# A change to a kernel

A Trainium2 kernel in Tile. Each change is traced through the code before it is run; then its result is given, and at the end why.

## The inputs

From the reference program:

~~~python
D_MODEL = 2048
BATCH = 1
SEQ = 256
DEPTH = 1
MLA_HEADS = 8
Q_LORA = 512
KV_LORA = 512
QK_NOPE = 128
QK_ROPE = 64
V_DIM = 128
ROPE_THETA = 10000.0
Q_BLOCK = 128
DIL_HEADS = 8
DIL_DIM = 128
DIL_PATTERNS = ((128, 1), (512, 4), (2048, 16))
DIL_BLOCK = 64
N_BRANCH = 2
D_FF = -(-8 * D_MODEL // (3 * 256)) * 256
RMS_EPS = 1e-6
NEG_INF = -1e30
D_IN = Q_LORA + KV_LORA + QK_ROPE + 3 * DIL_HEADS * DIL_DIM + N_BRANCH * D_MODEL
kernel_name = "hybrid_mla_dilated_gated_encoder"
_drawn_inputs = setup_inputs
def setup_inputs(seed: int = 0) -> dict:
    key = jax.random.key(seed)
    ks = jax.random.split(key, 22)
    def dense(k, fan_in, fan_out):
        return jax.random.normal(k, (DEPTH, fan_in, fan_out), jnp.float32) * fan_in ** -0.5
    def gain(k, n):
        return 1.0 + 0.05 * jax.random.normal(k, (DEPTH, n), jnp.float32)
    return {
        "x": jax.random.normal(ks[0], (BATCH, SEQ, D_MODEL), jnp.float32),
        "g_mix": gain(ks[1], D_MODEL),
        "w_in": dense(ks[2], D_MODEL, D_IN),
        "b_gate": 0.02 * jax.random.normal(ks[3], (DEPTH, N_BRANCH * D_MODEL), jnp.float32),
        "g_cq": gain(ks[4], Q_LORA),
        "w_uq": dense(ks[5], Q_LORA, MLA_HEADS * (QK_NOPE + QK_ROPE)),
        "g_ckv": gain(ks[6], KV_LORA),
        "w_ukv": dense(ks[7], KV_LORA, MLA_HEADS * (QK_NOPE + V_DIM)),
        "g_q_nope": gain(ks[8], QK_NOPE),
        "g_q_rope": gain(ks[9], QK_ROPE),
        "g_k_nope": gain(ks[10], QK_NOPE),
        "g_k_rope": gain(ks[11], QK_ROPE),
        "g_q_dil": gain(ks[12], DIL_DIM),
        "g_k_dil": gain(ks[13], DIL_DIM),
        "w_o_mla": dense(ks[14], MLA_HEADS * V_DIM, D_MODEL),
        "w_o_dil": dense(ks[15], DIL_HEADS * DIL_DIM, D_MODEL),
        "w_o": dense(ks[16], D_MODEL, D_MODEL),
        "g_ffn": gain(ks[17], D_MODEL),
        "w_gate_up": dense(ks[18], D_MODEL, 2 * D_FF),
        "w_down": dense(ks[19], D_FF, D_MODEL),
    }
def setup_inputs(seed=0):
    import zlib
    import numpy as np
    out = dict(_drawn_inputs(seed))
    spreads = {}
    factors = {'g_mix': 3.71,
     'b_gate': 8.0,
     'g_cq': 8.0,
     'g_ckv': 8.0,
     'g_q_nope': 8.0,
     'g_q_rope': 8.0,
     'g_k_nope': 8.0,
     'g_k_rope': 8.0,
     'g_q_dil': 8.0,
     'g_k_dil': 8.0,
     'g_ffn': 7.393}
    for name, (base, spread) in spreads.items():
        noise = np.random.default_rng([zlib.crc32(name.encode()), seed]).standard_normal(out[name].shape)
        drawn = base * np.exp(spread * noise) if base else spread * noise
        out[name] = __import__('jax').numpy.asarray(drawn.astype(out[name].dtype))
    for name, factor in factors.items():
        out[name] = (out[name] * factor).astype(out[name].dtype)
    return out
~~~

## The kernel

This version passes the check below. Parts that the changes do not touch are left out, as marked.

~~~python
import math
from collections import deque
from contextlib import ExitStack
import numpy as np
import concourse.bass as bass
import concourse.tile as tile
from concourse import mybir
from concourse._compat import with_exitstack
from concourse.masks import make_identity
F32 = mybir.dt.float32
F32R = mybir.dt.float32r
AF = mybir.ActivationFunctionType
ALU = mybir.AluOpType
AX = mybir.AxisListType
PSUM = bass.MemoryType.PSUM
P = 128
S = 256
NT = S // P
DM = 2048
KD = DM // P
QL = 512
KVL = 512
H = 8
NOPE = 128
ROPE = 64
DFF = 5632
EPS = 1e-6
NEG = -1e30
PATTERNS = ((128, 1), (512, 4), (2048, 16))
MLA_SCALE = (NOPE + ROPE) ** -0.5
DIL_SCALE = 128 ** -0.5
OFF_B = QL + KVL
OFF_GATE = OFF_B + ROPE + 3 * H * 128
CK = 2
AHEAD = 3
class Job:
    def __init__(self, gen, after=()):
        self.gen, self.after, self.ready, self.done = gen, tuple(after), 0, False
    def runnable(self, step):
        return not self.done and self.ready <= step and all(a.done for a in self.after)
    def advance(self, step):
        try:
            gap = next(self.gen)
            self.ready = step + gap
        except StopIteration:
            self.done = True
    def finish(self, step):
        for a in self.after:
            a.finish(step)
        while not self.done:
            self.advance(step)
class Group:
    def __init__(self, w, c0, n, ks, lhs, evac, needs=None, sizes=None):
# ... lines 54 to 75 stand in the diff
        return pss.tile([P, 1024], F32, name=name, tag="side")
    def f32(ap):
        return ap.bitcast(F32)
    xd = a["x"][0].rearrange("(t p) d -> p t d", p=P)
    od = out[0].rearrange("(t p) d -> p t d", p=P)
# ... lines 81 to 112 stand in the diff
        n = math.prod(ss.shape[1:])
        v = small(list(ss.shape), name + "_v")
        r = small(list(ss.shape), name)
        nc.gpsimd.tensor_scalar(v, ss, 1.0 / d, EPS, op0=ALU.mult, op1=ALU.add)
        flat = (lambda z: z) if len(ss.shape) == 2 else (lambda z: z.rearrange("p a b -> p (a b)"))
        nc.gpsimd.tensor_tensor(flat(r), flat(v), mhalf[:, :n], op=ALU.pow)
        return r
    def split_evac(hi, lo, ps, scale=None):
        if scale is None:
            nc.scalar.copy(hi, ps)
            nc.vector.tensor_sub(lo, ps, f32(hi))
        else:
            nc.scalar.activation(hi, ps, AF.Copy, scale=scale)
            nc.vector.scalar_tensor_tensor(lo, ps, scale, f32(hi), op0=ALU.mult, op1=ALU.subtract)
    class Act:
        def __init__(self, name, nk):
            self.name, self.nk = name, nk
            self.h, self.l = {}, {}
        def tiles(self, q):
            if q not in self.h:
                self.h[q] = t4([P, 4, S], f"{self.name}h{q}", F32R)
                self.l[q] = t4([P, 4, S], f"{self.name}l{q}", F32R)
            return self.h[q], self.l[q]
        def __call__(self, k):
            return self.h[k // 4][:, k % 4, :], self.l[k // 4][:, k % 4, :]
    def transpose_in(act, k0, nk, src, gname=None):
        ps = side(f"tr_{act.name}{k0}").rearrange("p (k s) -> p k s", s=S)
        for k in range(nk):
            for t in range(NT):
                nc.tensor.transpose(ps[:, k, t * P:(t + 1) * P], src(t, k0 + k), ident)
        h, l = act.tiles(k0 // 4)
        o = k0 % 4
        if gname is None:
            for i in range(0, nk, 2):
                j = min(i + 2, nk)
                split_evac(h[:, o + i:o + j], l[:, o + i:o + j], ps[:, i:j])
        else:
            for k in range(nk):
# ... lines 151 to 170 stand in the diff
    limited = deque()
    lat, cT, latjob = {}, {"cq": Act("cqT", 4), "ckv": Act("ckvT", 4)}, {}
    def evac_lat(which):
        def evac(ps, step):
            xstat.finish(step)
            c = t4([P, NT, 512], which)
            ss = small([P, NT], "ss" + which)
            sq = t4([P, NT, 512], "sq" + which)
# ... lines 179 to 191 stand in the diff
    segs = (("kr", 0, ROPE), ("qd", ROPE, 1024), ("kd", ROPE + 1024, 1024), ("vd", ROPE + 2048, 1024))
# ... lines 193 to 201 stand in the diff
    bdone = {}
    def evac_b(j):
        lo, hi = 448 * j, 448 * (j + 1)
        def evac(ps, step):
            for n, o, w in segs:
                b, e = max(lo, o), min(hi, o + w)
# ... lines 208 to 253 stand in the diff
    gr = small([P, 2, ROPE], "gr")
    rt = small([P, 4, NT, ROPE], "rt")
    tab = {}
    def load_late():
        nc.sync.dma_start(cosd, a["cosd"].rearrange("(t p) d -> p t d", p=P))
        nc.sync.dma_start(sind, a["sind"].rearrange("(t p) d -> p t d", p=P))
        for i, n in enumerate(("g_q_rope", "g_k_rope")):
            src = a[n][0]
# ... lines 262 to 308 stand in the diff
        ss = small([P, NT], "ss_kr")
        sq = small([P, NT, ROPE], "sq_kr")
        for t in range(NT):
# ... lines 312 to 322 stand in the diff
        yield 2
        ps = side("krps").rearrange("p (v s) -> p v s", s=S)
        for v in range(2):
            for t in range(NT):
                nc.tensor.transpose(ps[:, v, t * P:(t + 1) * P], km[:, t, v], ident)
# ... lines 328 to 335 stand in the diff
        nc.tensor.matmul(ps, ah, bl, start=False, stop=False)
# ... lines 337 to 399 stand in the diff
                for t in range(NT):
                    nc.tensor.transpose(ps[:, e, c, t * P:(t + 1) * P], pr[:, 2 * e + t, c * P:(c + 1) * P], ident)
        th, tl = t4([P, 2, 2, S], nm + "th", F32R), t4([P, 2, 2, S], nm + "tl", F32R)
        for e in range(2):
            split_evac(th[:, e], tl[:, e], ps[:, e])
        yield 2
# ... lines 406 to 429 stand in the diff
        b = sp.tile([P, 512], F32, name=f"bias{c}", tag="bias", bufs=2)
        src = a["b_gate"][0]
        nc.sync.dma_start(b, bass.AP(tensor=src.tensor, offset=src.offset + c * 512, ap=[[0, P], [1, 512]]))
        gbias[c] = b
    def gate_evac(ps, c, name):
        z = t4([P, NT, 512], name)
        for t in range(NT):
            nc.vector.scalar_tensor_tensor(z[:, t], ps[:, t], st["x"][:, t:t + 1], gbias[c], op0=ALU.mult, op1=ALU.add)
        return z
    def evac_g0(j):
        def evac(ps, step):
            g0[j] = gate_evac(ps, j, f"g0_{j}")
        return evac
    def evac_ya(j):
        def evac(ps, step):
            nc.scalar.activation(g0[j], g0[j], AF.Sigmoid)
            nc.vector.tensor_mul(g0[j], ps, g0[j])
        return evac
    def evac_g1(j):
        def evac(ps, step):
            tj[j] = gate_evac(ps, 4 + j, f"g1_{j}")
            nc.scalar.activation(tj[j], tj[j], AF.Sigmoid)
        return evac
    def evac_yb(j):
        def evac(ps, step):
            nc.vector.tensor_mul(tj[j], ps, tj[j])
            nc.vector.tensor_add(tj[j], tj[j], g0[j])
            def job():
                transpose_in(mT, 4 * j, 4, lambda t, k: tj[j][:, t, (k % 4) * P:(k % 4 + 1) * P])
                return
                yield
            mjobs[j] = Job(job())
            mjobs[j].ready = step + 2
            jobs.append(mjobs[j])
        return evac
    x1, hT, hjobs, xres = {}, Act("hT", KD), {}, {}
    ss2 = small([P, NT, 4], "ss2")
    def load_xres(j):
        xres[j] = t4([P, NT, 512], f"xres{j}")
        nc.sync.dma_start(xres[j], xd[:, :, j * 512:(j + 1) * 512])
    def evac_wo(j):
        def evac(ps, step):
            x1[j] = t4([P, NT, 512], f"x1_{j}")
            nc.vector.tensor_add(x1[j], ps, xres[j])
            sq = t4([P, NT, 512], f"sq1_{j}")
            for t in range(NT):
                nc.scalar.activation(sq[:, t], x1[j][:, t], AF.Square, accum_out=ss2[:, t, j:j + 1])
            def job():
                transpose_in(hT, 4 * j, 4, lambda t, k: x1[j][:, t, (k % 4) * P:(k % 4 + 1) * P], "g_ffn")
                return
                yield
            hjobs[j] = Job(job())
            hjobs[j].ready = step + 2
            jobs.append(hjobs[j])
            if j == 3:
                s = small([P, NT], "ss2s")
                nc.vector.tensor_reduce(s, ss2, axis=AX.X, op=ALU.add)
                st["2"] = rstd_of(s, DM, "r2")
        return evac
    sg, hidT, djobs = {}, {}, {}
    def evac_gate(half, i):
        def evac(ps, step):
            z = t4([P, NT, 512], f"sg{half}_{i}")
            for t in range(NT):
                nc.scalar.activation(z[:, t], ps[:, t], AF.Silu, scale=st["2"][:, t:t + 1])
            sg[half, i] = z
        return evac
    def evac_up(half, i):
        def evac(ps, step):
            z = sg[half, i]
            for t in range(NT):
                nc.vector.scalar_tensor_tensor(z[:, t], ps[:, t], st["2"][:, t:t + 1], z[:, t], op0=ALU.mult, op1=ALU.mult)
            def job():
                transpose_in(hidT[half], 4 * i, 4, lambda t, k: z[:, t, (k % 4) * P:(k % 4 + 1) * P])
                return
                yield
            djobs[half, i] = Job(job())
            djobs[half, i].ready = step + 2
            jobs.append(djobs[half, i])
        return evac
    def evac_down(half, j):
        def evac(ps, step):
            nc.vector.tensor_add(x1[j], ps, x1[j])
            if half == 1:
                nc.sync.dma_start(od[:, :, j * 512:(j + 1) * 512], x1[j])
        return evac
    groups = []
    need_x = {k: (lambda k=k: [xjobs[k // 2]]) for k in range(KD)}
    def g_in(c0, n, evac, needs=None, sizes=None):
        groups.append(Group(W["w_in"], c0, n, range(KD), xT, evac, needs or need_x, sizes))
    def g_b(j):
        g_in(OFF_B + 448 * j, 448, evac_b(j))
    g_in(0, 512, evac_lat("cq"), sizes=[1, 1, 2, 2, 2, 2, 2, 2, 2])
    g_in(512, 512, evac_lat("ckv"))
# ... lines 524 to 541 stand in the diff
    halves = (range(0, 6), range(6, 11))
    for half, js in enumerate(halves):
        hidT[half] = Act(f"hid{half}", 4 * len(js))
        for i, j in enumerate(js):
            nh = {k: (lambda k=k: [hjobs[k // 4]]) for k in range(KD)}
            groups.append(Group(W["w_gate_up"], 512 * j, 512, range(KD), hT, evac_gate(half, i), nh))
            groups.append(Group(W["w_gate_up"], DFF + 512 * j, 512, range(KD), hT, evac_up(half, i), nh))
        for j in range(4):
            wd = W["w_down"][js[0] * 512:(js[-1] + 1) * 512]
            groups.append(Group(wd, 512 * j, 512, range(4 * len(js)), hidT[half], evac_down(half, j),
                                {k: (lambda k=k, half=half: [djobs[half, k // 4]]) for k in range(4 * len(js))}))
    chunks = []
    for gi, g in enumerate(groups):
        ks, sizes = list(g.ks), list(g.sizes or [])
        while ks:
            n = sizes.pop(0) if sizes else CK
            chunks.append((g, gi, ks[:n], ks[0] == g.ks[0], len(ks) <= n))
            ks = ks[n:]
    wt, parts, gps = {}, {}, {}
    first_chunk = {}
# ... lines 562 to 570 stand in the diff
        src = g.w[ks[0] * P:(ks[-1] + 1) * P, g.c0:g.c0 + g.n]
        nc.sync.dma_start(t, src.rearrange("(k p) n -> p k n", p=P))
        wt[i] = t
    def split(i):
        g, gi, ks, _, _ = chunks[i]
        t = wt.pop(i)
        h = wp.tile([P, len(ks), g.n], F32R, name=f"wh{i}", tag="wh")
        l = wp.tile([P, len(ks), g.n], F32R, name=f"wl{i}", tag="wl")
        nc.scalar.copy(h, t)
        nc.vector.tensor_sub(l, t, f32(h))
        parts[i] = (h, l)
    def needs_of(i):
        g, gi, ks, _, _ = chunks[i]
        return [j for k in ks if k in g.needs for j in g.needs[k]()]
    def products(i):
        g, gi, ks, first, last = chunks[i]
        if first:
            gps[gi] = psm.tile([P, NT, 512], F32, name=f"g{gi}", tag="main")
        ps = gps[gi]
        h, l = parts.pop(i)
        for n, k in enumerate(ks):
            ah, al = g.lhs(k)
            for t in range(NT):
                s = slice(t * P, (t + 1) * P)
                mm3(ps[:, t, :g.n], ah[:, s], al[:, s], h[:, n], l[:, n], first and n == 0, last and n == len(ks) - 1)
        return ps
    names = [g.evac.__qualname__ for g in groups]
    def gidx(fn_name, nth=0):
        return [i for i, n in enumerate(names) if f".{fn_name}." in n][nth]
    def at(gi, fn, ahead=8):
        early.setdefault(max(0, first_chunk[gi] - ahead), []).append(fn)
    at(gidx("evac_b"), load_late)
    def load_tab():
        tab["t"] = t4([P, 2, NT, S], "tab").rearrange("p c t s -> p c (t s)")
        nc.sync.dma_start(tab["t"].rearrange("p c (t s) -> p c t s", t=NT),
                          a["tab"].rearrange("c (t p) s -> p c t s", p=P))
    at(gidx("evac_b", 5), load_tab)
    for j in range(4):
        at(gidx("evac_g0", j), lambda j=j: load_bias(j))
        at(gidx("evac_g1", j), lambda j=j: load_bias(4 + j))
# ... lines 611 to 631 stand in the diff
            fn()
        if i + AHEAD + 1 < n:
            load(i + AHEAD + 1)
        if i + 1 < n and chunks[i][1] == 0:
            for j in needs_of(i + 1):
                j.finish(i)
        for j in needs_of(i):
            j.finish(i)
        if i + AHEAD < n:
            split(i + AHEAD)
        ps = products(i)
        g, gi, _, _, last = chunks[i]
        if last:
            g.evac(ps, i)
            if gi in after_evac:
                after_evac[gi]()
            for nme in ("qd", "kd"):
                if bdone[nme].done and prep[nme] not in jobs and not prep[nme].done and nme not in st:
                    st[nme] = True
                    jobs.append(prep[nme])
        ran = 0
        while jobs and jobs[0].done:
            jobs.popleft()
        for j in list(jobs):
            if ran < 1 and j.runnable(i):
                j.advance(i)
                ran += 1
        while limited and limited[0].done:
            limited.popleft()
        for j in list(limited)[:2]:
            if ran < 1 and j.runnable(i):
                j.advance(i)
                ran += 1
    assert not any(not j.done for j in jobs) and not limited
_INS = ["x", "g_mix", "w_in", "b_gate", "g_cq", "w_uq", "g_ckv", "w_ukv", "g_q_nope", "g_q_rope", "g_k_nope",
        "g_k_rope", "g_q_dil", "g_k_dil", "w_o_mla", "w_o_dil", "w_o", "g_ffn", "w_gate_up", "w_down"]
def _tables():
    f = np.float32
    inv = np.power(f(10000.0), -np.arange(0, ROPE, 2, dtype=f) / f(ROPE)).astype(f)
    ang = np.arange(S, dtype=f)[:, None] * inv[None, :]
    cos, sin = np.cos(ang).astype(f), np.sin(ang).astype(f)
    d = np.abs(np.arange(S)[:, None] - np.arange(S)[None, :])
    count = np.zeros((S, S), np.int64)
    for window, dil in PATTERNS:
        count += (d % dil == 0) & (d // dil <= window // (2 * dil))
    logc = np.where(count > 0, np.log(np.maximum(count, 1).astype(np.float64)), NEG).astype(f)
    return {
        "cosd": np.concatenate([cos, cos], 1),
        "sind": np.concatenate([sin, sin], 1),
        "tab": np.stack([d.astype(f), logc]),
    }
def kernel(**inputs):
    import concourse.bacc as _bacc
# ... lines 685 to 688 left out
    for name, arr in given.items():
        arrays[f"in_{name}_dram"] = arr
        args[name] = nc.dram_tensor(f"in_{name}_dram", arr.shape, mybir.dt.from_np(arr.dtype), kind="ExternalInput").ap()
    out = nc.dram_tensor("out_0_dram", (1, S, DM), F32, kind="ExternalOutput").ap()
# ... lines 693 to 696 left out
~~~

## The check

Each version is built for the chip and then run in the instruction-level simulator with its race detector on. The run must end, and the outputs must be finite and agree with the reference within bounds. A version can fail by a data race, a semaphore race, a deadlock, NaN or inf, wrong values, a read of memory that it has not written, or a refusal by the build. The simulator fills memory that was never written with NaN and refuses most reads of bytes that still belong to an earlier tile. Tile gives a tile its slot at its first write; tiles of one tag take their slots in the order in which the code first writes them, while other ready work may be reordered; a deadlock over slots is found when the kernel is built.

## Change 1, to the kernel above

~~~diff
--- before.py
+++ after.py
@@ -54,22 +54,25 @@
         self.w, self.c0, self.n, self.ks = w, c0, n, ks
         self.lhs, self.evac, self.needs = lhs, evac, needs or {}
         self.sizes = sizes
+class Flag:
+    def __init__(self):
+        self.done = False
+    def finish(self, step):
+        assert self.done
+    def advance(self, step):
+        pass
 @with_exitstack
 def layer_kernel(ctx: ExitStack, tc: tile.TileContext, a: dict, out: bass.AP):
     nc = tc.nc
     cp = ctx.enter_context(tc.tile_pool(name="cp", bufs=1))
     wp = ctx.enter_context(tc.tile_pool(name="wp", bufs=AHEAD + 1))
-    tp = ctx.enter_context(tc.tile_pool(name="tp", bufs=33))
+    tp = ctx.enter_context(tc.tile_pool(name="tp", bufs=35))
     sp = ctx.enter_context(tc.tile_pool(name="sp", bufs=4))
     psm = ctx.enter_context(tc.tile_pool(name="psm", bufs=2, space=PSUM))
     pss = ctx.enter_context(tc.tile_pool(name="pss", bufs=2, space=PSUM))
     ctx.enter_context(tc.manual_schedule())
     def t4(shape, name, dt=F32):
         return tp.tile(shape, dt, name=name, tag="t4")
-    def t2(shape, name, dt=F32):
-        return sp.tile(shape, dt, name=name, tag="t2")
-    def t1(shape, name, dt=F32):
-        return sp.tile(shape, dt, name=name, tag="t1")
     def small(shape, name):
         return cp.tile(shape, F32, name=name)
     def side(name):
@@ -81,32 +84,40 @@
     W = {n: a[n][0] for n in ("w_in", "w_uq", "w_ukv", "w_o_mla", "w_o_dil", "w_o", "w_gate_up", "w_down")}
     ident = small([P, P], "ident")
     make_identity(nc, ident)
-    rows = [("g_mix", KD), ("g_cq", 4), ("g_ckv", 4), ("g_q_nope", 1), ("g_k_nope", 1),
-            ("g_q_dil", 1), ("g_k_dil", 1), ("g_ffn", KD)]
+    mhalf = small([P, 32], "mhalf")
+    nc.gpsimd.memset(mhalf, -0.5)
+    rows = [("g_cq", 4), ("g_ckv", 4), ("g_q_nope", 1), ("g_k_nope", 1), ("g_q_dil", 1), ("g_k_dil", 1), ("g_ffn", KD)]
     nrow = sum(n for _, n in rows)
-    grow = small([nrow, P], "grow")
+    gmix_rows, grow = small([KD, P], "gmix_rows"), small([nrow, P], "grow")
+    gmix, gcol = small([P, KD], "gmix"), small([P, nrow + 2], "gcol")
     gat, r0 = {}, 0
     for name, n in rows:
-        nc.sync.dma_start(grow[r0:r0 + n, :], a[name][0].rearrange("(k p) -> k p", p=P))
         gat[name] = r0
         r0 += n
-    xn = [[t4([P, 1024], f"xn{t}{c}") for c in range(2)] for t in range(NT)]
-    def load_x(c, lo, hi):
-        for t in range(NT):
-            nc.sync.dma_start(xn[t][c][:, lo:hi], xd[:, t, c * 1024 + lo:c * 1024 + hi])
-    load_x(0, 0, 256)
-    gcol = small([P, nrow + 2], "gcol")
-    mhalf = small([P, 32], "mhalf")
-    nc.gpsimd.memset(mhalf, -0.5)
+    def load_rows():
+        for name, n in rows:
+            nc.gpsimd.dma_start(grow[gat[name]:gat[name] + n, :], a[name][0].rearrange("(k p) -> k p", p=P))
+    xn = [t4([P, NT, 512], f"xn{c}") for c in range(4)]
+    def load_x(lo, hi):
+        nc.sync.dma_start(xn[lo // 512][:, :, lo % 512:(hi - 1) % 512 + 1], xd[:, :, lo:hi])
+    nc.gpsimd.dma_start(gmix_rows, a["g_mix"][0].rearrange("(k p) -> k p", p=P))
+    load_x(0, 256)
     pg = side("pg")
-    nc.tensor.transpose(pg[:, :nrow], grow, ident[:nrow, :nrow])
-    nc.scalar.copy(gcol[:, :nrow], pg[:, :nrow])
-    nc.vector.tensor_mul(gcol[:, nrow:nrow + 1], gcol[:, gat["g_q_nope"]:gat["g_q_nope"] + 1],
-                         gcol[:, gat["g_k_nope"]:gat["g_k_nope"] + 1])
-    nc.vector.tensor_mul(gcol[:, nrow + 1:nrow + 2], gcol[:, gat["g_q_dil"]:gat["g_q_dil"] + 1],
-                         gcol[:, gat["g_k_dil"]:gat["g_k_dil"] + 1])
+    nc.tensor.transpose(pg[:, :KD], gmix_rows, ident[:KD, :KD])
+    nc.scalar.copy(gmix, pg[:, :KD])
     gqk_mla, gqk_dil = gcol[:, nrow:nrow + 1], gcol[:, nrow + 1:nrow + 2]
+    def job_gains():
+        pg = side("pg2")
+        nc.tensor.transpose(pg[:, :nrow], grow, ident[:nrow, :nrow])
+        nc.scalar.copy(gcol[:, :nrow], pg[:, :nrow])
+        nc.vector.tensor_mul(gqk_mla, gain("g_q_nope", 0), gain("g_k_nope", 0))
+        nc.vector.tensor_mul(gqk_dil, gain("g_q_dil", 0), gain("g_k_dil", 0))
+        return
+        yield
+    gains = Job(job_gains())
     def gain(name, k):
+        if name == "g_mix":
+            return gmix[:, k:k + 1]
         i = gat[name] + k
         return gcol[:, i:i + 1]
     def rstd_of(ss, d, name):
@@ -151,20 +162,20 @@
                 split_evac(h[:, o + k], l[:, o + k], ps[:, k], gain(gname, k0 + k))
     xT = Act("xT", KD)
     def job_x(k0, nk):
-        transpose_in(xT, k0, nk, lambda t, k: xn[t][k // 8][:, (k % 8) * P:(k % 8 + 1) * P], "g_mix")
+        transpose_in(xT, k0, nk, lambda t, k: xn[k // 4][:, t, (k % 4) * P:(k % 4 + 1) * P], "g_mix")
         return
         yield
     xjobs = [Job(job_x(k, 2)) for k in range(0, KD, 2)]
-    ssx = small([P, NT, 2], "ssx")
+    ssx = small([P, NT, 4], "ssx")
     st = {}
     def job_xstat():
-        for c in range(2):
-            for t in range(NT):
-                sq = t4([P, 1024], f"sqx{t}{c}")
-                nc.scalar.activation(sq, xn[t][c], AF.Square, accum_out=ssx[:, t, c:c + 1])
-                yield 1
+        for c in range(4):
+            sq = t4([P, NT, 512], f"sqx{c}")
+            for t in range(NT):
+                nc.scalar.activation(sq[:, t], xn[c][:, t], AF.Square, accum_out=ssx[:, t, c:c + 1])
+            yield 1
         s2 = small([P, NT], "ssx2")
-        nc.vector.tensor_add(s2, ssx[:, :, 0], ssx[:, :, 1])
+        nc.vector.tensor_reduce(s2, ssx, axis=AX.X, op=ALU.add)
         st["x"] = rstd_of(s2, DM, "rx")
     xstat = Job(job_xstat())
     jobs = deque()
@@ -179,13 +190,15 @@
             for t in range(NT):
                 nc.vector.tensor_scalar_mul(c[:, t], ps[:, t], st["x"][:, t:t + 1])
                 nc.scalar.activation(sq[:, t], c[:, t], AF.Square, accum_out=ss[:, t:t + 1])
+            lat[which] = c
             st[which] = rstd_of(ss, 512, "r" + which)
             def job():
                 for k0 in (0, 2):
                     transpose_in(cT[which], k0, 2, lambda t, k: c[:, t, k * P:(k + 1) * P], "g_" + which)
                     if k0 == 0:
                         yield 1
-            latjob[which] = Job(job())
+            latjob[which] = Job(job(), [gains])
+            latjob[which].ready = step + 3
             jobs.append(latjob[which])
         return evac
     pb = {}
@@ -193,9 +206,10 @@
     def seg_tile(n):
         if n not in pb:
             if n == "kr":
-                z = small([P, NT, ROPE], "kr")
-                pb[n] = [z[:, t] for t in range(NT)]
-                st["kr_tile"] = z
+                st["kr_tile"] = small([P, NT, ROPE], "kr")
+                pb[n] = [st["kr_tile"][:, t] for t in range(NT)]
+            elif n == "vd":
+                pb[n] = [[t4([P, 1024], f"{n}{t}{c}", F32R) for c in "hl"] for t in range(NT)]
             else:
                 pb[n] = [t4([P, 1024], f"{n}{t}") for t in range(NT)]
         return pb[n]
@@ -208,46 +222,37 @@
                 if b < e:
                     dst = seg_tile(n)
                     for t in range(NT):
-                        if (j + t) % 2:
-                            nc.vector.tensor_scalar_mul(dst[t][:, b - o:e - o], ps[:, t, b - lo:e - lo], st["x"][:, t:t + 1])
+                        src, r = ps[:, t, b - lo:e - lo], st["x"][:, t:t + 1]
+                        if n == "vd":
+                            split_evac(dst[t][0][:, b - o:e - o], dst[t][1][:, b - o:e - o], src, r)
                         else:
-                            nc.scalar.activation(dst[t][:, b - o:e - o], ps[:, t, b - lo:e - lo], AF.Copy,
-                                                 scale=st["x"][:, t:t + 1])
+                            nc.scalar.activation(dst[t][:, b - o:e - o], src, AF.Copy, scale=r)
                     if e == o + w:
                         bdone[n].done = True
         return evac
-    class Flag:
-        done = False
-        def finish(self, step):
-            assert self.done
     for n in ("kr", "qd", "kd", "vd"):
         bdone[n] = Flag()
     mla = {}
-    def evac_uq(j):
-        def evac(ps, step):
-            if j == 0:
-                mla["qn"] = [t4([P, H, NOPE], f"qn{t}") for t in range(NT)]
-                mla["qr"] = t4([P, NT, H, ROPE], "qr")
+    def evac_uq(p):
+        def evac(ps, step):
+            mla["qk", p] = t4([P, 2, NT, 2, NOPE], f"qk{p}")
+            mla["r", p] = t4([P, 4, NT, 2, ROPE], f"aux{p}")
             v = ps[:, :, :384].rearrange("p t (h d) -> p t h d", h=2)
             for t in range(NT):
                 r = st["cq"][:, t:t + 1]
-                nc.vector.tensor_scalar_mul(mla["qn"][t][:, 2 * j:2 * j + 2], v[:, t, :, :NOPE], r)
-                nc.scalar.activation(mla["qr"][:, t, 2 * j:2 * j + 2], v[:, t, :, NOPE:], AF.Copy, scale=r)
-            if j == 3:
-                jobs.append(prep["q"])
-        return evac
-    def evac_ukv(j):
-        def evac(ps, step):
-            if j == 0:
-                mla["kn"] = [t4([P, H, NOPE], f"kn{t}") for t in range(NT)]
-                mla["v"] = [t4([P, H, 128], f"v{t}") for t in range(NT)]
+                nc.scalar.activation(mla["qk", p][:, 0, t], v[:, t, :, :NOPE], AF.Copy, scale=r)
+                nc.vector.tensor_scalar_mul(mla["r", p][:, 0, t], v[:, t, :, NOPE:], r)
+        return evac
+    def evac_ukv(p):
+        def evac(ps, step):
+            mla["v", p] = t4([P, 2, NT, 2, 128], f"v{p}", F32R)
             v = ps.rearrange("p t (h d) -> p t h d", h=2)
             for t in range(NT):
                 r = st["ckv"][:, t:t + 1]
-                nc.vector.tensor_scalar_mul(mla["kn"][t][:, 2 * j:2 * j + 2], v[:, t, :, :NOPE], r)
-                nc.scalar.activation(mla["v"][t][:, 2 * j:2 * j + 2], v[:, t, :, NOPE:], AF.Copy, scale=r)
-            if j == 3:
-                jobs.append(prep["k"])
+                nc.scalar.activation(mla["qk", p][:, 1, t], v[:, t, :, :NOPE], AF.Copy, scale=r)
+                split_evac(mla["v", p][:, 0, t], mla["v", p][:, 1, t], v[:, t, :, NOPE:], r)
+            attn["mla", p].ready = step + 1
+            limited.append(attn["mla", p])
         return evac
     cosd = small([P, NT, ROPE], "cosd")
     sind = small([P, NT, ROPE], "sind")
@@ -262,47 +267,14 @@
             nc.sync.dma_start(gr[:, i, :], bass.AP(tensor=src.tensor, offset=src.offset, ap=[[0, P], [1, ROPE]]))
             for m, tb in enumerate((cosd, sind)):
                 nc.vector.tensor_mul(rt[:, 2 * i + m], tb, gr[:, i, None, :].to_broadcast([P, NT, ROPE]))
-    def head_norm(tiles, name, d, ss_done=None):
-        nh = tiles[0].shape[1]
-        ss = small([P, NT, nh], "ss_" + name)
-        for t in range(NT):
-            sq = t4([P, nh, d], f"sq_{name}{t}")
-            nc.scalar.activation(sq, tiles[t], AF.Square)
-            nc.vector.tensor_reduce(ss[:, t], sq, axis=AX.X, op=ALU.add)
-        return ss
-    def scale_heads(tiles, r):
-        for t in range(NT):
-            nh, d = tiles[t].shape[1:]
-            nc.vector.tensor_mul(tiles[t], tiles[t], r[:, t, :, None].to_broadcast([P, nh, d]))
-    def rope(x, nh, i, name):
+    def rope(x, A, B, nh, i):
         c = rt[:, 2 * i, :, None, :].to_broadcast([P, NT, nh, ROPE])
         s = rt[:, 2 * i + 1, :, None, :].to_broadcast([P, NT, nh, ROPE])
-        A = t4([P, NT, nh, ROPE], name + "A")
-        B = t4([P, NT, nh, ROPE], name + "B")
         nc.vector.tensor_mul(A, x, c)
         nc.vector.tensor_mul(B, x, s)
         h = ROPE // 2
         nc.vector.tensor_sub(x[..., :h], A[..., :h], B[..., h:])
         nc.vector.tensor_add(x[..., h:], B[..., :h], A[..., h:])
-    def job_prep_q():
-        ss = head_norm(mla["qn"], "qn", NOPE)
-        yield 1
-        ssr = small([P, NT, H], "ss_qr")
-        sq = t4([P, NT, H, ROPE], "sq_qr")
-        nc.scalar.activation(sq, mla["qr"], AF.Square)
-        nc.vector.tensor_reduce(ssr, sq, axis=AX.X, op=ALU.add)
-        rn = rstd_of(ss, NOPE, "r_qn")
-        rr = rstd_of(ssr, ROPE, "r_qr")
-        yield 2
-        scale_heads(mla["qn"], rn)
-        yield 1
-        nc.vector.tensor_mul(mla["qr"], mla["qr"], rr[:, :, :, None].to_broadcast([P, NT, H, ROPE]))
-        rope(mla["qr"], H, 0, "ropeq")
-    def job_prep_k():
-        ss = head_norm(mla["kn"], "kn", NOPE)
-        rn = rstd_of(ss, NOPE, "r_kn")
-        yield 2
-        scale_heads(mla["kn"], rn)
     krT = {}
     def job_prep_kr():
         kr = st["kr_tile"]
@@ -312,11 +284,12 @@
             nc.scalar.activation(sq[:, t], kr[:, t], AF.Square, accum_out=ss[:, t:t + 1])
         r = rstd_of(ss, ROPE, "r_kr")
         yield 2
-        x = t1([P, NT, 1, ROPE], "krx")
+        aux = t4([P, 4, NT, 2, ROPE], "auxk")
+        x = aux[:, 0, :, :1]
         for t in range(NT):
             nc.vector.tensor_scalar_mul(x[:, t, 0], kr[:, t], r[:, t:t + 1])
-        rope(x, 1, 1, "ropek")
-        km = t2([P, NT, 2, 128], "krm")
+        rope(x, aux[:, 1, :, :1], aux[:, 2, :, :1], 1, 1)
+        km = t4([P, NT, 2, 128], "krm")
         nc.gpsimd.memset(km, 0.0)
         nc.vector.tensor_copy(km[:, :, 0, :ROPE], x[:, :, 0])
         nc.vector.tensor_copy(km[:, :, 1, ROPE:], x[:, :, 0])
@@ -328,8 +301,7 @@
         krT["h"] = cp.tile([P, 2, S], F32R, name="krTh")
         krT["l"] = cp.tile([P, 2, S], F32R, name="krTl")
         split_evac(krT["h"], krT["l"], ps[:, :2])
-    prep = {"q": Job(job_prep_q()), "k": Job(job_prep_k()), "kr": Job(job_prep_kr(), [bdone["kr"]])}
-    Flag.advance = lambda self, step: None
+    prep = {"kr": Job(job_prep_kr(), [bdone["kr"]])}
     oT = {"mla": Act("oaT", H), "dil": Act("obT", H)}
     def mm3(ps, ah, al, bh, bl, first, last):
         nc.tensor.matmul(ps, ah, bh, start=first, stop=False)
@@ -337,63 +309,83 @@
         nc.tensor.matmul(ps, al, bh, start=False, stop=last)
     def job_attn(kind, p):
         h0 = 2 * p
+        nm = f"{kind}{p}"
         if kind == "mla":
-            q, k, v, g, sc = mla["qn"], mla["kn"], mla["v"], gqk_mla, MLA_SCALE
+            qk, aux = mla["qk", p], mla["r", p]
+            ss, v, r = (small([P, 12], f"{nm}{c}") for c in ("ss", "vv", "rr"))
+            sq = t4([P, 2, NT, 2, NOPE], nm + "sq")
+            for c in range(2):
+                nc.scalar.activation(sq[:, c], qk[:, c], AF.Square)
+            nc.scalar.activation(aux[:, 1], aux[:, 0], AF.Square)
+            nc.vector.tensor_reduce(ss[:, :8], sq.rearrange("p c t h d -> p (c t h) d"), axis=AX.X, op=ALU.add)
+            nc.vector.tensor_reduce(ss[:, 8:], aux[:, 1].rearrange("p t h d -> p (t h) d"), axis=AX.X, op=ALU.add)
+            for b, e, d in ((0, 8, NOPE), (8, 12, ROPE)):
+                nc.gpsimd.tensor_scalar(v[:, b:e], ss[:, b:e], 1.0 / d, EPS, op0=ALU.mult, op1=ALU.add)
+            nc.gpsimd.tensor_tensor(r, v, mhalf[:, :12], op=ALU.pow)
+            yield 2
+            z = qk.rearrange("p c t h d -> p (c t h) d")
+            nc.vector.tensor_mul(z, z, r[:, :8, None].to_broadcast([P, 8, NOPE]))
+            z = aux[:, 0].rearrange("p t h d -> p (t h) d")
+            nc.vector.tensor_mul(z, z, r[:, 8:, None].to_broadcast([P, 4, ROPE]))
+            rope(aux[:, 0], aux[:, 1], aux[:, 2], 2, 0)
+            yield 2
+            q, k = ([qk[:, c, t] for t in range(NT)] for c in range(2))
+            g, sc = gqk_mla, MLA_SCALE
+            vh, vl = ([mla["v", p][:, c, t] for t in range(NT)] for c in range(2))
         else:
-            q, k, v = ([z.rearrange("p (h d) -> p h d", h=H) for z in pb[n]] for n in ("qd", "kd", "vd"))
-            g, sc = gqk_dil, DIL_SCALE
-        nm = f"{kind}{p}"
+            q, k = ([z.rearrange("p (h d) -> p h d", h=H)[:, h0:h0 + 2] for z in pb[n]] for n in ("qd", "kd"))
+            vh, vl = ([pb["vd"][t][c].rearrange("p (h d) -> p h d", h=H)[:, h0:h0 + 2] for t in range(NT)]
+                      for c in range(2))
+            g = gqk_dil
         ps = side(nm + "qk").rearrange("p (c h s) -> p c h s", c=2, h=2)
         for c, z in enumerate((q, k)):
             for e in range(2):
                 for t in range(NT):
-                    nc.tensor.transpose(ps[:, c, e, t * P:(t + 1) * P], z[t][:, h0 + e], ident)
+                    nc.tensor.transpose(ps[:, c, e, t * P:(t + 1) * P], z[t][:, e], ident)
         qh, ql = t4([P, 2, 2, S], nm + "qkh", F32R), t4([P, 2, 2, S], nm + "qkl", F32R)
         split_evac(qh[:, 0], ql[:, 0], ps[:, 0], g)
         split_evac(qh[:, 1], ql[:, 1], ps[:, 1])
+        yield 1
         if kind == "mla":
             pr = side(nm + "r")
             for t in range(NT):
-                nc.tensor.transpose(pr[:, t * P:(t + 1) * P],
-                                    mla["qr"][:, t, h0:h0 + 2].rearrange("p h d -> p (h d)"), ident)
-            rh, rl = t1([P, S], nm + "rh", F32R), t1([P, S], nm + "rl", F32R)
-            split_evac(rh, rl, pr[:, :S])
+                nc.tensor.transpose(pr[:, t * P:(t + 1) * P], aux[:, 0, t].rearrange("p h d -> p (h d)"), ident)
+            rhl = sp.tile([P, 2, S], F32R, name=nm + "rhl", tag="rhl", bufs=2)
+            split_evac(rhl[:, 0], rhl[:, 1], pr[:, :S])
         else:
             A = t4([P, 2, NT, S], nm + "A")
             for e in range(2):
                 slope = 2.0 ** (-8.0 * (h0 + e + 1) / H)
                 nc.vector.scalar_tensor_tensor(A[:, e], tab["t"][:, 0], -slope, tab["t"][:, 1],
                                                op0=ALU.mult, op1=ALU.add)
-        vh, vl = t2([P, NT, 2, 128], nm + "vh", F32R), t2([P, NT, 2, 128], nm + "vl", F32R)
-        for t in range(NT):
-            nc.scalar.copy(vh[:, t], v[t][:, h0:h0 + 2])
-            nc.vector.tensor_sub(vl[:, t], v[t][:, h0:h0 + 2], f32(vh[:, t]))
-        yield 2
+        yield 1
         ps = side(nm + "s").rearrange("p (h t s) -> p h t s", h=2, t=NT)
         for e in range(2):
             for t in range(NT):
                 s = slice(t * P, (t + 1) * P)
                 mm3(ps[:, e, t], qh[:, 0, e, s], ql[:, 0, e, s], qh[:, 1, e], ql[:, 1, e], True, kind != "mla")
                 if kind == "mla":
-                    mm3(ps[:, e, t], rh[:, s], rl[:, s], krT["h"][:, e], krT["l"][:, e], False, True)
+                    mm3(ps[:, e, t], rhl[:, 0, s], rhl[:, 1, s], krT["h"][:, e], krT["l"][:, e], False, True)
         pr = t4([P, 4, S], nm + "p")
         sv = ps.rearrange("p h t s -> p (h t) s")
-        mx = sp.tile([P, 3, 4], F32, name=nm + "mx", tag="mx")
+        mx = sp.tile([P, 4, 4], F32, name=nm + "mx", tag="mx")
         if kind == "mla":
             src, esc = sv, sc
         else:
-            nc.vector.scalar_tensor_tensor(pr.rearrange("p a s -> p (a s)"), sv.rearrange("p a s -> p (a s)"), sc,
-                                           A.rearrange("p h t s -> p (h t s)"), op0=ALU.mult, op1=ALU.add)
+            for e in range(2):
+                for t in range(NT):
+                    nc.vector.scalar_tensor_tensor(pr[:, 2 * e + t], sv[:, 2 * e + t], st["rqd"][:, t, h0 + e:h0 + e + 1],
+                                                   A[:, e, t], op0=ALU.mult, op1=ALU.add)
             src, esc = pr, 1.0
         nc.vector.tensor_reduce(mx[:, 0], src, axis=AX.X, op=ALU.max)
         nc.vector.tensor_scalar_mul(mx[:, 1], mx[:, 0], -esc)
         for i in range(4):
             nc.scalar.activation(pr[:, i], src[:, i], AF.Exp, bias=mx[:, 1, i:i + 1], scale=esc,
                                  accum_out=mx[:, 2, i:i + 1])
-        rl_ = sp.tile([P, 4], F32, name=nm + "rl", tag="rl")
-        nc.vector.reciprocal(rl_, mx[:, 2])
-        nc.vector.tensor_mul(pr, pr, rl_[:, :, None].to_broadcast([P, 4, S]))
-        yield 3
+        yield 1
+        nc.vector.reciprocal(mx[:, 3], mx[:, 2])
+        nc.vector.tensor_mul(pr, pr, mx[:, 3, :, None].to_broadcast([P, 4, S]))
+        yield 1
         ps = side(nm + "pt").rearrange("p (h c s) -> p h c s", h=2, c=2)
         for e in range(2):
             for c in range(2):
@@ -406,24 +398,33 @@
         ps = side(nm + "o").rearrange("p (h s) -> p h s", s=S)
         for e in range(2):
             for c in range(2):
-                mm3(ps[:, e], vh[:, c, e], vl[:, c, e], th[:, e, c], tl[:, e, c], c == 0, c == 1)
+                mm3(ps[:, e], vh[c][:, e], vl[c][:, e], th[:, e, c], tl[:, e, c], c == 0, c == 1)
         oh, ol = oT[kind].tiles(p // 2)
         o = (p % 2) * 2
         split_evac(oh[:, o:o + 2], ol[:, o:o + 2], ps[:, :2])
     def job_prep_dil(n):
         z = [t.rearrange("p (h d) -> p h d", h=H) for t in pb[n]]
-        ss = head_norm(z, n, 128)
+        ss = small([P, NT, H], "ss_" + n)
+        for t in range(NT):
+            sq = t4([P, H, 128], f"sq_{n}{t}")
+            nc.scalar.activation(sq, z[t], AF.Square)
+            nc.vector.tensor_reduce(ss[:, t], sq, axis=AX.X, op=ALU.add)
+            yield 1
         r = rstd_of(ss, 128, "r_" + n)
         yield 2
-        scale_heads(z, r)
+        if n == "qd":
+            st["rqd"] = small([P, NT, H], "rqd")
+            nc.vector.tensor_scalar_mul(st["rqd"], r, DIL_SCALE)
+        else:
+            for t in range(NT):
+                nc.vector.tensor_mul(z[t], z[t], r[:, t, :, None].to_broadcast([P, H, 128]))
+                yield 1
     for n in ("qd", "kd"):
         prep[n] = Job(job_prep_dil(n), [bdone[n]])
     attn = {}
     for p in range(4):
-        attn["mla", p] = Job(job_attn("mla", p), [prep["q"], prep["k"], prep["kr"]])
-    for p in range(4):
+        attn["mla", p] = Job(job_attn("mla", p), [prep["kr"], gains])
         attn["dil", p] = Job(job_attn("dil", p), [prep["qd"], prep["kd"], bdone["vd"]])
-    limited.extend(attn.values())
     g0, tj, mT, gbias = {}, {}, Act("mT", KD), {}
     mjobs = {}
     def load_bias(c):
@@ -524,18 +525,24 @@
     g_b(0)
     for j in range(4):
         groups.append(Group(W["w_uq"], 384 * j, 384, range(4), cT["cq"], evac_uq(j), {0: lambda: [latjob["cq"]]}))
-    for j in range(4):
         groups.append(Group(W["w_ukv"], 512 * j, 512, range(4), cT["ckv"], evac_ukv(j), {0: lambda: [latjob["ckv"]]}))
-    for j in range(1, 7):
-        g_b(j)
+        g_b(j + 1)
+    g_b(5)
+    g_b(6)
     for j in range(4):
         g_in(OFF_GATE + 512 * j, 512, evac_g0(j))
-    for j in range(4):
+    def out_mla(j):
         groups.append(Group(W["w_o_mla"], 512 * j, 512, range(H), oT["mla"], evac_ya(j),
                             {k: (lambda k=k: [attn["mla", k // 2]]) for k in range(H)}))
-        g_in(OFF_GATE + 2048 + 512 * j, 512, evac_g1(j))
+    def out_dil(j):
         groups.append(Group(W["w_o_dil"], 512 * j, 512, range(H), oT["dil"], evac_yb(j),
                             {k: (lambda k=k: [attn["dil", k // 2]]) for k in range(H)}))
+    for j in range(4):
+        out_mla(j)
+        g_in(OFF_GATE + 2048 + 512 * j, 512, evac_g1(j))
+        if j:
+            out_dil(j - 1)
+    out_dil(3)
     for j in range(4):
         groups.append(Group(W["w_o"], 512 * j, 512, range(KD), mT, evac_wo(j),
                             {k: (lambda k=k: [mjobs[k // 4]]) for k in range(KD)}))
@@ -562,9 +569,6 @@
     for i, c in enumerate(chunks):
         first_chunk.setdefault(c[1], i)
     early = {}
-    def at_group(pred, fn, ahead=6):
-        gi = next(i for i, g in enumerate(groups) if pred(i, g))
-        early.setdefault(max(0, first_chunk[gi] - ahead), []).append(fn)
     def load(i):
         g, gi, ks, _, _ = chunks[i]
         t = wp.tile([P, len(ks), g.n], F32, name=f"w{i}", tag="w")
@@ -611,21 +615,26 @@
         at(gidx("evac_wo", j), lambda j=j: load_xres(j))
     after_evac = {}
     after_evac[gidx("evac_b", 0)] = lambda: jobs.append(prep["kr"])
+    after_evac[gidx("evac_b", 6)] = lambda: limited.extend(attn["dil", p] for p in range(4))
     n = len(chunks)
     for i in range(min(AHEAD + 1, n)):
         load(i)
         if i == 0:
-            load_x(0, 256, 512)
+            load_x(256, 512)
         if i == 1:
-            load_x(0, 512, 1024)
+            load_x(512, 1024)
         if i == 2:
-            load_x(1, 0, 1024)
+            load_x(1024, 1536)
+        if i == 3:
+            load_x(1536, 2048)
+            load_rows()
     xjobs[0].finish(0)
     for i in range(min(AHEAD, n)):
         split(i)
         if i + 1 < 2:
             xjobs[i + 1].finish(0)
-    jobs.append(xstat)
+    jobs.extend((gains, xstat))
+    gains.ready = 5
     xstat.ready = 6
     for i in range(n):
         for fn in early.get(i, ()):
~~~

### Trace

**Step 1. Hunks in diff order.**
- `Flag` moves to module level and becomes an instance class with `advance`. Pool `tp` goes from 33 to 35 buffers; tags `t2` and `t1` disappear from `sp`.
- Gains: `g_mix` gets `gmix_rows`/`gmix`; the other rows (28) go to `grow`/`gcol` through `job_gains`. `xn` becomes four `[P, NT, 512]` tiles.
- `job_x`, `job_xstat`: new indices; `ssx` is `[P, NT, 4]`.
- `latjob` waits on `gains`; `vd` becomes four F32R tiles, high and low for each t.
- `evac_uq`/`evac_ukv`: one `qk`, `r` and `v` tile per head pair.
- `rope` takes its scratch; `head_norm`, `scale_heads` and the q/k preps vanish; `krx` and `krm` move to tag `t4`.
- `job_attn`: per-pair norm, three `small` tiles per pair, tag `rhl`, `mx` grows to `[P, 4, 4]`, tag `rl` goes.
- `job_prep_dil`: q scale kept in `rqd`.
- Group order changes; loads of x and rows are reissued; `gains` joins `jobs`.

**Step 2. Flag.** `bdone[n] = Flag()` is built after the class, and `Job.runnable` reads only `a.done`. `def advance(self, step)` replaces the later lambda. `finish` asserts `done`, so callers must come after `evac_b` completes the segment; that is Step 6.

**Step 3. Gains.** `load_rows()` runs at load i == 3, after `gat` is filled. `job_gains` transposes `grow` `[28, 128]` with `ident[:28, :28]`, writes columns 0..27, then 28 and 29 of the 30-column `gcol`. `gain` is defined before any job runs. The readers `"g_cq"`, `"g_ckv"` go through `Job(job(), [gains])`; `attn["mla", p]` lists `gains`. `"g_ffn"` and `gqk_dil` come much later: `gains.ready = 5` puts it first in `jobs`, and the latent `finish` forces it anyway. `transpose_in` for xT uses `gmix`, copied before the loop. Names and writers agree.

**Step 4. x.** `load_x(0, 256)` gives `xn[0][:, :, 0:256]`; `load_x(256, 512)` gives `(511 % 512) + 1 = 512`; `load_x(512, 1024)` gives tile 1 whole; the last is tile 3 whole. `job_x` at k = 15 reads `xn[3][:, t, 384:512]`. All sixteen columns have writers. `job_xstat` fills ssx columns 0..3 and reduces over the last axis into `[P, NT]`.

**Step 5. Shapes and engine rules.** `qk` is 2·2·2·128 = 1024 elements, `aux` 4·2·2·64 = 1024, `v` the same. `ss[:, :8]` receives c·t·h = 8, `ss[:, 8:]` t·h = 4; `r[:, 8:]` has the matching order. PSUM tiles are read by ScalarE and VectorE only; the new gpsimd `tensor_scalar` and `tensor_tensor` pow lines touch `ss`, `v`, `r`, `mhalf`, all SBUF. `split_evac(..., src, r)` on `vd` has one PSUM tensor input and one SBUF input with a `[P, 1]` scalar. `z[t][:, e]` is `[P, 128]` since `z` is already sliced to the pair. `vh[c][:, e]` is `[P, 128]` for both kinds.

In the dilated scores, the q norm times `DIL_SCALE` multiplies each query row as a per-partition scalar, and `A` is added after it; the gain product sits on q's transposed side and the k norm on k. The arithmetic equals the earlier form.

**Step 6. Order of work.** For p = 0, `evac_ukv` appends the attention, `after` = `[prep["kr"], gains]`; `prep["kr"]` is appended to `jobs` after `evac_b(0)`; column 448 > 64, so `bdone["kr"].done` is set there. `evac_b(6)` covers 2688..3136, which ends `vd` at 64 + 3072 = 3136, then `limited.extend` of the dilated jobs. `out_dil(j)` calls `finish`, by which time the flags are set. `evac_yb(j)` needs `tj[j]` from `evac_g1(j)`: `out_dil(j - 1)` follows g1(j), and `out_dil(3)` follows g1(3). `tab` is loaded before b(5), `load_bias` before each use. These close.

**Step 7. t4 slots.** In the dilated stretch the live tiles are xT 8, qd 2, kd 2, vd 4, tab 1, oaT 4, obT up to 4, g0 up to 4, and about six temporaries: about 35 against 35. It is tight, but g0 and obT fill gradually and a waiting write only needs releases already in front of it. No certain cycle appears from the printed lines; it remains an open risk.

**Step 8. Space: does the larger pool fit?** Per partition, with each tile padded to 32 bytes.
- `tp`: 35 · 4096 = 143360.
- `wp`: three tags · 4 buffers · (2·512·4 = 4096) = 49152; sum 192512.
- `sp`: bias 2·2048, rhl 2·2048, mx 4·64 = 8448; sum 200960.
- `cp`: ident 512, mhalf 128, gmix_rows 512, grow 512, gmix 64, gcol 128, ssx 32 = 1888.
- ssx2, rx_v, rx 96; latents 6·32 = 192; kr 512; sum 2688.
- cosd, sind, gr 3·512, rt 2048; sum 6272.
- ss_kr, r_kr_v, r_kr 96, sq_kr 512; krTh and krTl 4096; sum 10976.
- Attention `ss`, `v`, `r`: 4·3·64 = 768; dilated preps 6·64 = 384; rqd 64; sum 12192.
- ss2, ss2s, r2_v, r2 128; `cp` = 12320.

Total 213280 bytes. The Trainium skill's SBUF page gives 224 KiB active less 16 KiB of DMA scratch, about 208 KiB = 212992. The version is 288 bytes over.

**Step 9. The same sum on the passing version.** `tp` 33·4096 = 135168, `wp` 49152, t2 8192, t1 4096, bias 4096, mx 256, rl 128: 201088. `cp`: 512 + 512 + 192 + 128 + 32 + 96 + 192 + 512 + 3584 + 608 + 4096, then q/k norms 9·64 = 576, dilated 384, final 128: 11552. Total 212640, which is 352 under the limit and consistent with its passing. The trade of t2/t1 for two t4 and `rhl` is neutral (12288 against 12288); the growth of 640 is in the constants: gmix_rows 512, the twelve attention statistics, and rqd. Without the 32-byte padding the new total would be about 212720 and would fit, so the finding rests on padding.

**Step 10. Weighing.** Data flow, names, order and engine rules close. The sum in Step 8 overshoots the usable bytes, and a space refusal precedes any run. Second is a slot deadlock from Step 7, only possible. The forecast is a build refusal for lack of SBUF space, with moderate confidence because the margin is 288 bytes.

Verdict before the run: the build refuses it (chance of passing: 38 in 100).

### Result

The version was refused by the build.

~~~text
ValueError: Not enough space for pool "sp" with 8.25 kb per partition, max_allocated=0 in MemoryType.SB. There was 7.8125 kb per partition left
  Pool allocated at kernel.py:70
  line 703, in kernel: layer_kernel(tc, args, out)
~~~

## Trying a fix

Step 8 found this fault: pool "sp" needs 8.25 kb, its 8448 bytes, and 7.8125 kb, 8000 bytes, was left. The real shortfall is 448 bytes against its 288. The `gmix_rows` staging tile, 512 bytes in `cp`, is read once, so a `t4` slot can hold it.

~~~diff
--- before.py
+++ after.py
@@ -89,5 +89,5 @@
     rows = [("g_cq", 4), ("g_ckv", 4), ("g_q_nope", 1), ("g_k_nope", 1), ("g_q_dil", 1), ("g_k_dil", 1), ("g_ffn", KD)]
     nrow = sum(n for _, n in rows)
-    gmix_rows, grow = small([KD, P], "gmix_rows"), small([nrow, P], "grow")
+    gmix_rows, grow = t4([KD, P], "gmix_rows"), small([nrow, P], "grow")
     gmix, gcol = small([P, KD], "gmix"), small([P, nrow + 2], "gcol")
     gat, r0 = {}, 0
~~~

Dropping 512 bytes from `cp` leaves 8512 for the 8448 of "sp", 64 to spare. `tp` keeps 35 slots of 4096 bytes. The staging tile takes one at the start, beside four `xn` tiles and the first xT tiles, and frees it after one transpose. The open risk is the slot count of the dilated stretch, which the space refusal may have hidden. Chance of passing: 77 in 100.

The patched version passed the check.

The pass confirms that 512 bytes fewer in `cp` make room for "sp", and that no slot deadlock or data race arises with 35 `tp` buffers and `gmix_rows` among them; the patched version was not run on a chip. The patch cures the fault for the check and adds one early user of a `t4` slot. `grow`, also 512 bytes in `cp`, is another place to mend.

## Why change 1 failed

The pools' sum of padded bytes must stay within the usable space. The rule is the build's space check; the Trainium skill's SBUF page, with about 208 KiB usable, gives the same direction. The kernel before the change was protected by its smaller `cp`: what its 33 `t4` buffers saved, `t2` and `t1` in `sp` took up again.

On a chip. The build refuses this version, so no program exists and nothing reaches a chip.

The trace in hindsight. The forecast was right; Step 8 decided it. False there: "288 bytes over"; the message gives 8448 − 8000 = 448. Step 10 repeats it in "the margin is 288 bytes". Also false, in Step 3, is that `gains.ready = 5` puts the job first in `jobs`: `jobs.extend((gains, xstat))` gives it that place, and `gains.ready = 5` only keeps the loop from advancing it before step 5. The printed tiles recount to 12320 for `cp`, so 160 bytes are unaccounted for; their owner is not printed. Step 9's totals recount correctly, and with the same 160 bytes its margin would be 192, still a fit. Its list for the growth of 640 is incomplete: the named tiles sum to 1344, from which the removed q/k norm tiles (576) and `rl` in `sp` (128) must be taken, so `cp` alone grew by 768. Step 7's slot count was a rough guess; the patched version keeps 35 buffers and passed, so that possible deadlock is absent there.

To carry over. When a change adds or enlarges tiles or raises a pool's `bufs` near the SBUF limit, total every pool in padded bytes, including small constants in the `bufs=1` pool, since a byte-neutral trade of tags can still be tipped over by a few hundred bytes of new statistics.
